# A change to a kernel

A Trainium2 kernel in Tile. Each change is traced through the code before it is run; then its result is given, and at the end why.

## The inputs

From the reference program:

~~~python
D_MODEL = 1024
BATCH = 1
SEQ = 128
DEPTH = 1
DEC_BATCH = 1
DEC_SEQ = 2048
PAST_LEN = 128
GRID_W = 64
N_ATT_HEADS = 8
HEAD_DIM = 64
ATT_WIDTH = N_ATT_HEADS * HEAD_DIM
ATT_SCALE = HEAD_DIM ** -0.5
WIN_ROWS = 8
WIN_COLS = 16
LRU_WIDTH = D_MODEL // 2
LRU_BLOCKS = 8
LRU_BLOCK = LRU_WIDTH // LRU_BLOCKS
CONV_W = 4
CONV_LEFT = 2
LRU_C = 8.0
MIX_WIDTH = ATT_WIDTH + LRU_WIDTH
IN_COLS = 3 * ATT_WIDTH + 2 * LRU_WIDTH
D_FF = -(-8 * D_MODEL // (3 * 256)) * 256
EPS = 1e-6
NEG_INF = -1e30
kernel_name = 'hybrid_natten_rglru_diffusion_step'
_drawn_inputs = setup_inputs
def setup_inputs(seed: int = 0) -> dict:
    key = jax.random.key(seed)
    ks = jax.random.split(key, 32)
    def nrm(k, shape, scale):
        return jax.random.normal(k, shape, jnp.float32) * scale
    u = jax.random.uniform(ks[16], (DEPTH, 2, LRU_WIDTH), jnp.float32, 0.9, 0.999)
    return {
        'x_prompt': nrm(ks[0], (BATCH, SEQ, D_MODEL), 1.0),
        'x_sample': nrm(ks[1], (DEC_BATCH, DEC_SEQ, D_MODEL), 1.0),
        'cache_k': nrm(ks[2], (DEC_BATCH, DEPTH, PAST_LEN, N_ATT_HEADS, HEAD_DIM), 1.0),
        'cache_v': nrm(ks[3], (DEC_BATCH, DEPTH, PAST_LEN, N_ATT_HEADS, HEAD_DIM), 1.0),
        'state_lru': nrm(ks[4], (DEC_BATCH, DEPTH, 2, LRU_WIDTH), 0.5),
        'c': nrm(ks[5], (DEC_BATCH, D_MODEL), 1.0),
        'c_ctx': nrm(ks[6], (D_MODEL,), 1.0),
        'w_mod': nrm(ks[7], (DEPTH, D_MODEL, 6 * D_MODEL), 0.5 * D_MODEL ** -0.5),
        'b_mod': nrm(ks[8], (DEPTH, 6 * D_MODEL), 0.02),
        'norm1': 1.0 + nrm(ks[9], (DEPTH, D_MODEL), 0.02),
        'norm2': 1.0 + nrm(ks[10], (DEPTH, D_MODEL), 0.02),
        'w_in': nrm(ks[11], (DEPTH, D_MODEL, IN_COLS), D_MODEL ** -0.5),
        'w_out': nrm(ks[12], (DEPTH, MIX_WIDTH, D_MODEL), MIX_WIDTH ** -0.5),
        'rpb': nrm(ks[13], (DEPTH, N_ATT_HEADS, 2 * WIN_ROWS - 1, 2 * WIN_COLS - 1), 0.1),
        'conv_w': nrm(ks[14], (DEPTH, CONV_W, LRU_WIDTH), CONV_W ** -0.5),
        'conv_b': nrm(ks[15], (DEPTH, LRU_WIDTH), 0.02),
        'lru_a': jnp.log(u) - jnp.log1p(-u),
        'lru_wr': nrm(ks[17], (DEPTH, 2, LRU_BLOCKS, LRU_BLOCK, LRU_BLOCK), LRU_BLOCK ** -0.5),
        'lru_br': nrm(ks[18], (DEPTH, 2, LRU_WIDTH), 0.02),
        'lru_wi': nrm(ks[19], (DEPTH, 2, LRU_BLOCKS, LRU_BLOCK, LRU_BLOCK), LRU_BLOCK ** -0.5),
        'lru_bi': nrm(ks[20], (DEPTH, 2, LRU_WIDTH), 0.02),
        'w_gate': nrm(ks[21], (DEPTH, D_MODEL, D_FF), D_MODEL ** -0.5),
        'w_up': nrm(ks[22], (DEPTH, D_MODEL, D_FF), D_MODEL ** -0.5),
        'w_down': nrm(ks[23], (DEPTH, D_FF, D_MODEL), D_FF ** -0.5),
        'norm_final': 1.0 + nrm(ks[24], (D_MODEL,), 0.02),
    }
def setup_inputs(seed=0):
    import zlib
    import numpy as np
    out = dict(_drawn_inputs(seed))
    spreads = {}
    factors = {'cache_k': 3.859,
     'cache_v': 3.146,
     'state_lru': 8.0,
     'norm1': 2.896,
     'norm2': 8.0,
     'rpb': 8.0,
     'lru_br': 8.0,
     'lru_bi': 8.0,
     'norm_final': 2.852}
    for name, (base, spread) in spreads.items():
        noise = np.random.default_rng([zlib.crc32(name.encode()), seed]).standard_normal(out[name].shape)
        drawn = base * np.exp(spread * noise) if base else spread * noise
        out[name] = __import__('jax').numpy.asarray(drawn.astype(out[name].dtype))
    for name, factor in factors.items():
        out[name] = (out[name] * factor).astype(out[name].dtype)
    return out
~~~

## The kernel

This version passes the check below. Parts that the changes do not touch are left out, as marked.

~~~python
from contextlib import ExitStack
import concourse.bass as bass
import concourse.tile as tile
from concourse import mybir
F32 = mybir.dt.float32
F32R = mybir.dt.float32r
BF16 = mybir.dt.bfloat16
AF = mybir.ActivationFunctionType
OP = mybir.AluOpType
PSUM = bass.MemoryType.PSUM
DRAM = bass.MemoryType.DRAM
D = 1024
NTOK = 2176
NT = 17
KT = 8
NFF = 22
EPS = 1e-6
NEG = -1e30
P_C, P_N1, P_N2, P_CW, P_CB, P_LA, P_BR, P_BI, P_ST, NP = 0, 16, 24, 32, 48, 52, 60, 68, 76, 84
ROWS = [(0, 12, 4, 0), (4, 16, 0, 1), (12, 16, 0, 1), (20, 12, 0, 2)]
COLS = [(0, 24, 8, 0), (8, 32, 0, 1), (24, 32, 0, 1), (40, 24, 0, 2)]
UPCHUNKS = [list(range(6, 12)), list(range(12, 17)), list(range(0, 6))]
T_ROWS = [12, 16, 12]
T_COLS = [24, 32, 24]
def mask_offsets():
    off, o = {}, 0
    for rt in range(3):
        for ct in range(3):
            off[rt, ct] = o
            o += T_ROWS[rt] * T_COLS[ct]
    return off, o
MOFF, MW = mask_offsets()
def f32(ap):
    return ap.bitcast(F32)
def spans(tiles, i, j):
    out = []
    for n, t in enumerate(tiles):
        a, b = max(i, 128 * n), min(j, 128 * n + 128)
        if a < b:
            c = 128 * t + a - 128 * n
            if out and out[-1][2] + out[-1][1] - out[-1][0] == c:
                out[-1] = (out[-1][0], b - i, out[-1][2])
            else:
                out.append((a - i, b - i, c))
    return out
class Body:
    def __init__(self, tc, A):
        self.tc, self.nc, self.A = tc, tc.nc, A
        self.late = []
    def pool(self, name, side=None, space=None):
        kw = dict(name=name, bufs=1, reuse_waits="tile")
        if side is not None:
            kw["side"] = side
        if space is not None:
            kw["space"] = space
            if space == DRAM:
                kw.pop("reuse_waits")
        return self.tc.alloc_tile_pool(**kw)
    def store(self, dst, src):
        self.late.append((dst, src))
    def step(self):
        for dst, src in self.late:
            self.nc.sync.dma_start(dst, src)
        self.late = []
    def b1(self):
        return self.ps.tile([128, 512], F32, name="b1", bufs=4)
    def b2(self):
        return self.ps.tile([128, 1024], F32, name="b2", bufs=2)
    def mm(self):
        return self.ps.tile([128, 512], F32, name="mm", bufs=4)
    def ax(self):
        return self.ps.tile([128, 512], F32, name="ax", bufs=4)
    def split(self, hi, lo, src, he, le):
        if he == "act":
            self.nc.scalar.activation(hi, src, AF.Copy)
        elif he == "dve":
            self.nc.vector.tensor_copy(hi, src)
        else:
            self.nc.gpsimd.tensor_scalar(hi, src, 1.0, 0.0, op0=OP.mult, op1=OP.add)
        e = self.nc.vector if le == "dve" else self.nc.gpsimd
        e.tensor_sub(lo, src, f32(hi))
    def weight(self, pool, src, tag, rawtag, bufs, he, le, rawbufs=2, width=1024):
        raw = pool.tile([128, width], F32, name=rawtag, bufs=rawbufs)
        self.nc.sync.dma_start(raw, src)
        hi = pool.tile([128, width], F32R, name=tag + "h", bufs=bufs)
        lo = pool.tile([128, width], F32R, name=tag + "l", bufs=bufs)
        self.split(hi, lo, raw, he, le)
        return hi, lo
    def rstd(self, pool, x, junk):
        nc = self.nc
        ss = pool.tile([128, 4], F32, name="ss", bufs=3)
        nc.scalar.activation(junk, x, AF.Square, accum_out=ss[:, 0:1])
        nc.gpsimd.tensor_scalar(ss[:, 1:2], ss[:, 0:1], 1.0 / D, EPS, op0=OP.mult, op1=OP.add)
        nc.gpsimd.tensor_tensor(ss[:, 2:3], ss[:, 1:2], self.mhalf, op=OP.pow)
        return ss[:, 2:3]
    def setup(self):
# ... lines 97 to 100 left out
        self.qh = dp.tile([4, 128, NTOK], F32R, name="qh_s")
        self.ql = dp.tile([4, 128, NTOK], F32R, name="ql_s")
        self.ks = dp.tile([8, 128, 2304], F32R, name="ks_s")
        self.vr = dp.tile([2048, 512], F32, name="vr_s")
        self.vs = dp.tile([4, 8, 128, 512], F32, name="vs_s")
        self.vctx = dp.tile([128, 512], F32, name="vctx_s")
        self.lrs = dp.tile([4, 128, 4, NTOK], F32, name="lrs_s")
        self.mix = dp.tile([8, 128, NTOK], F32, name="mix_s")
        self.x2s = dp.tile([NT, 128, D], F32, name="x2_s")
        self.acts = dp.tile([NFF, 128, NTOK], F32, name="act_s")
        self.gs = dp.tile([4, 1024], F32, name="g_s")
        self.h2s = dp.tile([8, 128, NTOK], F32, name="h2_s")
        self.tzs = dp.tile([8, 128, 512], F32, name="tz_s")
        self.prm = cp.tile([128, NP], F32, name="prm")
        nc.sync.dma_start(self.prm, A["prm"])
        self.ident = cp.tile([128, 128], F32, name="ident")
        nc.sync.dma_start(self.ident, A["ident"])
        self.mhalf = cp.tile([128, 1], F32, name="mhalf")
        nc.vector.memset(self.mhalf, -0.5)
        self.A1 = cp.tile([128, 8, 2], F32, name="A1")
        self.B1 = cp.tile([128, 8, 2], F32, name="B1")
        self.A2 = cp.tile([128, 8, 2], F32, name="A2")
        self.B2 = cp.tile([128, 8, 2], F32, name="B2")
        self.st = cp.tile([128, 8], F32, name="st")
        self.bstate = cp.tile([128, 4], F32, name="bstate")
        self.c8 = cp.tile([128, 8], F32, name="c8")
        self.nc8 = cp.tile([128, 8], F32, name="nc8")
        self.c16 = cp.tile([128, 8], F32, name="c16")
        self.carry = cp.tile([128, 4], F32, name="carry")
        self.sc = cp.tile([128, 8, 32], F32, name="sc")
    def silu_c(self):
        nc = self.nc
        nc.vector.memset(self.sc, 0.0)
        for r in range(2):
            nc.scalar.activation(self.sc[:, :, r], self.prm[:, P_C + 8 * r:P_C + 8 * r + 8], AF.Silu)
    def adaln_load(self, b, k, wp):
        t = []
        for h in range(2):
            wm = wp.tile([128, 1024], F32, name="wm", bufs=4)
            self.nc.sync.dma_start(wm, self.A["w_mod"][128 * k:128 * k + 128,
                                                       2048 * b + 1024 * h:2048 * b + 1024 * h + 1024])
            t.append(wm)
        return t
    def adaln_part(self, ps, wm, k, first, last):
        for g in range(4):
            self.nc.tensor.matmul(ps[32 * g:32 * g + 32, :], self.sc[:, k, :],
                                  wm[g // 2][:, 512 * (g % 2):512 * (g % 2) + 512], start=first, stop=last)
    def adaln_steps(self, b, wp, ep, M):
        bm = ep.tile([128, 640], F32, name="eg", bufs=3)[:, :512]
# ... lines 150 to 169 left out
    def columns(self, M):
        t = self.ax()
        for j in range(4):
            self.nc.tensor.transpose(t[:, 128 * j:128 * j + 128], M[:, 128 * j:128 * j + 128], self.ident)
        return t.rearrange("p (j g r) -> p j g r", j=4, g=4)
    def shift_cols(self, dst, t, g0):
        for g in range(2):
            self.nc.vector.tensor_copy(dst[:, 4 * g:4 * g + 4, :], t[:, :, g0 + g, 0:2])
    def scale_cols(self, dst, t, g0, norm):
        for g in range(2):
            n = self.prm[:, norm + 4 * g:norm + 4 * g + 4]
            self.nc.vector.scalar_tensor_tensor(dst[:, 4 * g:4 * g + 4, :], t[:, :, g0 + g, 0:2], 1.0,
                                                n[:, :, None].to_broadcast([128, 4, 2]),
                                                op0=OP.add, op1=OP.mult)
    def keep_row(self, i, M, g0, r):
        for h in range(2):
            row = 32 * (g0 + h) + r
            self.store(self.gs[i:i + 1, 512 * h:512 * h + 512], M[row:row + 1, :])
    def grow(self, dst, i):
        s = self.gs[i:i + 1, :]
        self.nc.sync.dma_start(dst, bass.AP(tensor=s.tensor, offset=s.offset, ap=[[0, 128], [1, D]]))
    def decay(self, wp):
        nc = self.nc
        a = self.prm[:, P_LA:P_LA + 8]
        e = wp.tile([128, 8], F32, name="dk_e")
        z = wp.tile([128, 8], F32, name="dk_z")
        z2 = wp.tile([128, 8], F32, name="dk_z2")
        s = wp.tile([128, 8], F32, name="dk_s")
# ... lines 198 to 216 left out
    def normed(self, xp, x, bufs):
        xh = xp.tile([128, D], F32, name="xh", bufs=bufs)
        rs = self.rstd(xp, x, xh)
        self.nc.vector.tensor_scalar(xh, x, rs, None, op0=OP.mult)
        return xh
    def transposed(self, xh, psum, evac):
        for i in range(2):
            t = psum()
            for k in range(4):
                self.nc.tensor.transpose(t[:, 128 * k:128 * k + 128],
                                         xh[:, 512 * i + 128 * k:512 * i + 128 * k + 128], self.ident)
            evac(4 * i, t.rearrange("p (k n) -> p k n", k=4))
    def modulate_steps(self, xh, dst, Am, Bm, r, psum):
        nc = self.nc
        parts = []
        self.transposed(xh, psum, lambda k, t: parts.append((k, t)))
        yield
        for k, t in parts:
            nc.vector.tensor_mul(dst[:, k:k + 4], t, Am[:, k:k + 4, r:r + 1].to_broadcast([128, 4, 128]))
        nc.gpsimd.tensor_add(dst, dst, Bm[:, :, r:r + 1].to_broadcast([128, KT, 128]))
    def phase1(self):
# ... lines 238 to 240 left out
        hp = self.pool("p1")
        self.lp = lp = self.pool("lru")
        wp = ep = hp
        self.Mg = hp.tile([128, 512], F32, name="Mg")
# ... lines 245 to 247 left out
        R, W = {}, {}
        def raw_weights(i):
            if i < len(seq):
                R[i] = wp.tile([128, 1024], F32, name="wr", bufs=3)
                nc.sync.dma_start(R[i], A["win"][seq[i]])
        def weights(i):
            if i < len(seq):
                hi = wp.tile([128, 1024], F32R, name="wh", bufs=3)
                lo = wp.tile([128, 1024], F32R, name="wl", bufs=3)
                self.split(hi, lo, R.pop(i), "dve", "gp")
                W[i] = hi, lo
        def load_x(t):
            x = xp.tile([128, D], F32, name="x", bufs=2)
            nc.sync.dma_start(x, A["x"][128 * t:128 * t + 128, :])
            return x
        self.silu_c()
        hf = xp.tile([128, KT, 640], F32, name="hf")
        M0 = ep.tile([128, 640], F32, name="eg", bufs=3)[:, :512]
        bm = ep.tile([128, 640], F32, name="eg", bufs=3)[:, :512]
        ps = self.ax()
        xt, wm, xh = {}, {}, {}
        def turn0(t):
            x = xt.pop(t)
            rs = self.rstd(xp, x, xp.tile([128, D], F32, name="xh", bufs=1))
            nc.vector.tensor_scalar(x, x, rs, None, op0=OP.mult)
            self.transposed(x, self.mm, lambda i, z: nc.scalar.activation(
                hf[:, i:i + 4, 128 * t:128 * t + 128], z, AF.Copy))
        def load_w(k):
            wm[k] = self.adaln_load(0, k, xp)
# ... lines 277 to 301 left out
        self.gwh = lp.tile([128, 16, 128], F32R, name="gwh")
        self.gwl = lp.tile([128, 16, 128], F32R, name="gwl")
        graw = []
        for i in range(2):
            graw.append(xp.tile([128, 1024], F32, name="wm", bufs=4))
            nc.sync.dma_start(graw[i], A["gw"][i])
        def gate_weights(i):
            self.split(self.gwh[:, 8 * i:8 * i + 8].rearrange("p a b -> p (a b)"),
                       self.gwl[:, 8 * i:8 * i + 8].rearrange("p a b -> p (a b)"), graw[i], "act", "gp")
        def cached_keys():
            ck = ep.tile([128, 640], F32, name="eg", bufs=3)[:, :512]
            nc.sync.dma_start(ck, A["ckT"])
            ckh = ep.tile([128, 640], F32R, name="eh", bufs=2)[:, :512]
            ckl = ep.tile([128, 640], F32R, name="el", bufs=2)[:, :512]
            self.split(ckh, ckl, ck, "act", "dve")
            for p in range(4):
                self.store_k(p, ckh[:, 128 * p:128 * p + 128], ckl[:, 128 * p:128 * p + 128], 2048, 128)
        def split_chunk(c):
            n = 640 if c == 0 else 512
            hi, lo = [], []
            for k in range(KT):
                h = hp.tile([128, 640], F32R, name=f"hh{k}")
                l = hp.tile([128, 640], F32R, name=f"hl{k}")
# ... lines 325 to 338 left out
        for c in range(4):
# ... lines 340 to 356 left out
            if c < 3:
                xl, xs = [], []
                for j, t in enumerate(chunks[c + 1]):
# ... lines 360 to 362 left out
                    def turn(xs=xs, j=j, c=c):
                        if j == 0:
                            hfs[c + 1] = xp.tile([128, KT, 640], F32, name="hf")
                        hfn = hfs[c + 1]
                        g = self.modulate_steps(xs.pop(0), hfn[:, :, 128 * j:128 * j + 128], self.A1, self.B1, 0,
                                                self.ax)
                        next(g)
                        xs.append(g)
# ... lines 371 to 393 left out
            if c == 3:
                def early():
                    xp.release()
                    self.att_early()
                def early_b():
                    lp.release()
                    self.att_more()
# ... lines 401 to 430 left out
                    def pend(c=c, vps=vps, m=m):
                        if m == 3:
                            for j, t in enumerate(chunks[c]):
                                self.v_out(ep, t, vps[j])
# ... lines 435 to 442 left out
                    def pend(c=c, i=i, m=m, ps=ps, pcs=pcs, n=n):
                        if i < 4:
                            self.xb_out(lp, c, m, ps, pcs)
                        elif i < 8:
                            self.q_out(ep, c, m, ps, pcs)
                        elif i < 12:
                            self.k_out(ep, c, m, ps, pcs)
                        else:
                            self.y_out(ep, c, m, ps, pcs, n)
# ... lines 452 to 463 left out
    def toeplitz(self, h, qrs):
        r = self.A["rpb"]
        for qr in qrs:
            src = bass.AP(tensor=r.tensor, offset=r.offset + h * 23 * 47 + (7 - qr) * 47,
                          ap=[[1, 16], [47, 16], [1, 32]])
            self.nc.sync.dma_start(self.tzs[h, 16 * qr:16 * qr + 16].rearrange("p (i j) -> p i j", j=32), src)
    def q_out(self, ep, c, m, ps, pcs):
        nc = self.nc
        qh = ep.tile([128, 640], F32R, name="eh", bufs=2)
        ql = ep.tile([128, 640], F32R, name="el", bufs=2)
        qf = ep.tile([128, 640], F32, name="eg", bufs=3)
# ... lines 475 to 490 left out
    def store_k(self, m, h, l, col, n):
        nc = self.nc
        d = f32(self.ks[2 * m:2 * m + 2].rearrange("h p c -> (h p) c"))
        s = slice(col, col + n)
        hs = d[0:64, s]
        self.store(bass.AP(tensor=hs.tensor, offset=hs.offset, ap=[[192 * 2304, 2], [2304, 64], [1, n]]),
                          f32(h))
        self.store(d[64:192, s], f32(l))
    def k_out(self, ep, c, m, ps, pcs):
        nc = self.nc
        kh = ep.tile([128, 640], F32R, name="eh", bufs=2)
        kl = ep.tile([128, 640], F32R, name="el", bufs=2)
# ... lines 503 to 505 left out
        if c == 0:
            kc = ep.tile([128, 128], F32, name="kc")
# ... lines 508 to 513 left out
    def v_out(self, ep, t, ps):
        nc = self.nc
        v = ep.tile([128, 640], F32, name="eg", bufs=3)[:, :512]
        nc.scalar.activation(v, ps, AF.Copy)
        if t == 0:
            nc.sync.dma_start(self.A["v"], v)
            nc.sync.dma_start(self.vctx, v)
            return
        nc.sync.dma_start(self.vr[128 * (t - 1):128 * t, :], v)
    def v_window(self, G, w):
        c0, wc = COLS[w][:2]
        src = self.vr.rearrange("(r c) d -> r c d", c=64)[4 * G:4 * G + 4, c0:c0 + wc]
        self.nc.sync.dma_start(self.vs[w, G, 0:4 * wc].rearrange("(r c) d -> r c d", c=wc), src)
    def xb_out(self, lp, c, m, ps, pcs):
        nc = self.nc
        x = lp.tile([128, 648], F32, name=f"xb{m}")
# ... lines 530 to 543 left out
        if c < 3:
            h = lp.tile([128, 4], F32, name=f"halo{m}", bufs=2)
            nc.vector.tensor_copy(h, last)
            self.halo[m] = h
    def y_out(self, ep, c, m, ps, pcs, n):
        nc = self.nc
        g = ep.tile([128, 640], F32, name="eg", bufs=3)
        for p, (i, j) in zip(ps, pcs):
            nc.scalar.activation(g[:, i:j], p[:, :j - i], AF.Gelu_apprx_tanh)
        s0 = 0 if c == 0 else 128 + 512 * c
        self.store(self.lrs[m, :, 3, s0:s0 + n], g[:, :n])
    def lru(self, c, m):
# ... lines 556 to 563 left out
        xc = lp.tile([128, 640], F32, name="xc", bufs=2)
# ... lines 565 to 573 left out
        xh = lp.tile([128, 640], F32R, name="xch")
        xl = lp.tile([128, 640], F32R, name="xcl")
# ... lines 576 to 578 left out
        def products(d, g):
            wi = (m * 2 + d) * 2 + g
            ps[g] = []
            for i, j in pcs:
                p = self.ax()
                for n, (a, b) in enumerate(((self.gwh, xh), (self.gwh, xl), (self.gwl, xh))):
                    nc.tensor.matmul(p[:, :j - i], a[:, wi, :], b[:, i:j], start=(n == 0), stop=(n == 2))
                ps[g].append(p)
        def sigmoids(d, g):
            dst = lp.tile([128, 640], F32, name="rg" if g == 0 else "ig", bufs=2)
            (rt if g == 0 else it)[d] = dst
            col = (P_BR if g == 0 else P_BI) + 4 * d + m
            for p, (i, j) in zip(ps[g], pcs):
                nc.scalar.activation(dst[:, i:j], p[:, :j - i], AF.Sigmoid, bias=prm[:, col:col + 1])
        def inputs(d):
            nc.gpsimd.tensor_mul(it[d][:, :L], it[d][:, :L], xc[:, :L])
# ... lines 595 to 604 left out
        for d in range(2):
            col = 4 * d + m
            a = at[d] = lp.tile([128, 640], F32, name="ag", bufs=2)
            nc.scalar.activation(a[:, :L], rt[d][:, :L], AF.Exp, scale=self.c8[:, col:col + 1])
            s = lp.tile([128, 640], F32, name="sg", bufs=2)
# ... lines 610 to 620 left out
        h = lp.tile([128, 640], F32, name="sg", bufs=2)
# ... lines 622 to 635 left out
    def backward(self, bp):
# ... lines 637 to 639 left out
        T = {}
        def load(i):
            if i < len(seq):
                m, s0, n = seq[i]
                T[i] = bp.tile([128, 4, 512], F32, name="bk", bufs=3)
                nc.sync.dma_start(T[i][:, :, :n], self.lrs[m, :, :, s0:s0 + n])
# ... lines 646 to 664 left out
    def split_wo(self, pool, raw, k):
        h = pool.tile([128, D], F32R, name=f"woh{k}")
        l = pool.tile([128, D], F32R, name=f"wol{k}")
        self.split(h, l, raw, "act", "dve")
        self.wo[k] = (h, l)
    def att_early(self):
        nc, A = self.nc, self.A
        self.ta = tp = self.pool("atta", side="right")
        self.K, self.TZ, self.Q, self.Q2, self.V = {}, {}, {}, {}, {}
        self.msk = tp.tile([128, MW], BF16, name="msk")
        nc.sync.dma_start(self.msk, A["msk"])
        self.vc = tp.tile([128, 512], F32, name="vc")
        nc.sync.dma_start(self.vc, A["cv"])
        self.vx = tp.tile([128, 512], F32, name="vx")
        nc.sync.dma_start(self.vx, self.vctx)
    def att_more(self):
        self.te = self.pool("attb", side="right")
        self.load_bias(0)
        self.load_rows(0, 0)
    def load_bias(self, p):
        for h in range(2):
            T = self.TZ[p, h] = self.te.tile([128, 16, 32], F32, name="tz", bufs=4)
            self.nc.sync.dma_start(T.rearrange("p i j -> p (i j)"), self.tzs[2 * p + h])
    def load_keys(self, p):
        for h in range(2):
            k = self.K[p, h] = self.ta.tile([128, 2304], F32R, name=f"k{h}", bufs=2)
            self.nc.sync.dma_start(f32(k), f32(self.ks[2 * p + h]))
    def load_rows(self, p, rb):
        nc, tp = self.nc, self.te
        ctx = rb == 4
        c0, nq = 512 * rb, 128 if ctx else 512
        for h in range(2):
            q = self.Q[p, rb, h] = tp.tile([128, 512], F32R, name=f"q{h}", bufs=3)
# ... lines 698 to 700 left out
        q = self.Q2[p, rb] = tp.tile([128, 512], F32R, name="q2", bufs=3)
        nc.sync.dma_start(f32(q[:, :nq]), f32(self.ql[p, :, c0:c0 + nq]))
        if not ctx:
            row0, nr = ROWS[rb][:2]
            for G in range(row0 // 4, (row0 + nr) // 4):
                if (p, G) not in self.V:
                    v = self.V[p, G] = tp.tile([128, 4, 128], F32, name="vg", bufs=9)
# ... lines 708 to 710 left out
    def phase2(self):
# ... lines 712 to 719 left out
        bts = [tp.tile([128, 640], F32, name=f"bt{i}") for i in range(4)]
# ... lines 721 to 745 left out
        def geom(blk):
            p, rb, cb = blk
            if rb == 4:
                return 512, 0, 128
            nr, wc = ROWS[rb][1], COLS[cb][1]
            return 512 - nr * wc, nr // 4, 4 * wc
        P, SM, PT, T2 = {}, {}, {}, {}
        def scores(u):
# ... lines 754 to 761 left out
            S = self.b2()
# ... lines 763 to 771 left out
            P[u] = tp.tile([128, 640], F32, name="pt", bufs=5)
            SM[u] = tp.tile([128, 4], F32, name="sm", bufs=6)
# ... lines 774 to 776 left out
        def probs(u):
            off = geom(u[0])[0]
            x, sm = P[u][:, off:640], SM[u]
            nc.scalar.activation(x, x, AF.Exp, bias=sm[:, 0:1], scale=-1.0, accum_out=sm[:, 1:2])
            nc.vector.reciprocal(sm[:, 2:3], sm[:, 1:2])
            nc.gpsimd.tensor_scalar(x, x, sm[:, 2:3], 0.0, op0=OP.mult, op1=OP.add)
        def probs_T(u):
# ... lines 784 to 786 left out
            T = PT[u] = tp.tile([128, 640], F32, name="pT", bufs=4)
# ... lines 788 to 801 left out
        def values(blk):
            p, rb, cb = blk
            off, ng, w4 = geom(blk)
            O = self.b1()
            T = [PT.pop((blk, h)) for h in range(2)]
# ... lines 807 to 815 left out
            if (p, rb) not in MO:
                MO[p, rb] = tp.tile([128, 512], F32, name="mo", bufs=3)
# ... lines 818 to 826 left out
        def rest():
            yield from self.backward(bp)
            nc.sync.dma_start(A["st"], self.st)
            yield
            ks, raw = (4, 5, 6, 7, 0), {}
            for i in range(len(ks) + 1):
                if i < len(ks):
                    raw[i] = bp.tile([128, 4, 512], F32, name="bk", bufs=3)[:, 0:2].rearrange("p a b -> p (a b)")
                    nc.sync.dma_start(raw[i], A["w_out"][128 * ks[i]:128 * ks[i] + 128, :])
                if i:
                    self.split_wo(self.wop, raw.pop(i - 1), ks[i - 1])
                yield
        rest = rest()
        units = [(b, h) for b in blocks for h in range(2)]
        nu = len(units)
        LA = 3
# ... lines 843 to 887 left out
    def opened(self):
        self.oe = self.pool("ope")
        self.M, self.raw = {}, {}
    def load_mix(self, t):
        raw = self.raw[t] = self.oe.tile([128, KT, 128], F32, name="mr")
        self.nc.sync.dma_start(raw, self.mix[:, :, 128 * t:128 * t + 128].rearrange("k p n -> p k n"))
    def split_mix(self, t):
        mh = self.oe.tile([128, KT, 128], F32R, name="mh", bufs=2)
        ml = self.oe.tile([128, KT, 128], F32R, name="ml", bufs=2)
        self.split(mh, ml, self.raw.pop(t), "act", "dve")
        self.M[t] = mh, ml
    def phase3a(self):
# ... lines 900 to 902 left out
        M, X = self.M, {}
        self.load_mix(tiles[0])
        self.hp = self.pool("hpa", side="right")
        self.sg = self.pool("stg", side="right")
        op = self.pool("op", side="right")
        raw = {k: op.tile([128, D], F32, name="x", bufs=3) for k in (1, 2, 3)}
# ... lines 909 to 914 left out
        g1 = [op.tile([128, D], F32, name=f"g1{r}") for r in range(2)]
        for r in range(2):
            self.grow(g1[r], r)
        def load_x(t):
            X[t] = op.tile([128, D], F32, name="x", bufs=3)
            nc.sync.dma_start(X[t], A["x"][128 * t:128 * t + 128, :])
        def product(t):
# ... lines 922 to 933 left out
            x2 = op.tile([128, D], F32, name="x2", bufs=2)
# ... lines 935 to 940 left out
        def norm(t, xh):
            r = 1 if t == 0 else 0
            h2 = op.tile([128, KT, 128], F32, name="h2", bufs=2)
            for _ in self.modulate_steps(xh, h2, self.A2, self.B2, r, self.b1):
                pass
            self.store(self.h2s[:, :, 128 * t:128 * t + 128].rearrange("k p n -> p k n"), h2)
        load_x(tiles[0])
        prev = None
        for i, t in enumerate(tiles):
            self.step()
            if i + 1 < NT:
                load_x(tiles[i + 1])
                self.split_mix(tiles[i + 1])
            if i + 2 < NT:
                self.load_mix(tiles[i + 2])
            xh = product(t)
            if prev is not None:
                norm(*prev)
            prev = t, xh
            if i == 14:
                self.early_ffn()
# ... lines 962 to 967 left out
    def stage_tokens(self, tiles):
        half = 64 * len(tiles)
        c0 = 128 * tiles[0]
        x = {}
        for i in range(2):
            for j in range(2):
                t = self.sg.tile([128, 4, 384], F32, name=f"st{i}{j}")
                src = self.h2s[4 * i:4 * i + 4, :, c0 + half * j:c0 + half * j + half]
                self.nc.sync.dma_start(t[:, :, :half], src.rearrange("k p n -> p k n"))
                x[i, j] = t[:, :, :half]
        return half, x
    def early_sums(self, st):
        half, x = st
        t = self.sg.tile([128, 4, 384], F32, name="stt")[:, :, :half]
        self.nc.gpsimd.tensor_sub(t, x[0, 1], x[0, 0])
        x["T1"] = t
        self.nc.gpsimd.tensor_sub(x[0, 1], x[1, 1], x[0, 1])
    def token_operand(self, st, op, pool):
        nc = self.nc
        half, x = st
        src = {0: (0, 0), 1: "T1", 2: (0, 0), 3: (1, 1), 4: (0, 1), 5: (1, 0), 6: (1, 0)}[op]
        if op == 2:
            nc.vector.tensor_sub(x[0, 0], x[1, 1], x["T1"])
        if op == 6:
            nc.gpsimd.tensor_sub(x[1, 0], x[1, 0], x[0, 0])
        hi = pool.tile([128, 4, 384], F32R, name=f"b{op}h")
        lo = pool.tile([128, 4, 384], F32R, name=f"b{op}l")
        self.split(hi[:, :, :half], lo[:, :, :half], x[src], "act", "dve")
        self.B[op] = hi, lo
    def early_ffn(self):
        self.B = {}
        self.first = self.stage_tokens(UPCHUNKS[0])
        self.wraw = {}
        for n in range(2):
            self.load_pair(n)
        self.early_sums(self.first)
        for op in range(2):
            self.token_operand(self.first, op, self.hp)
    def load_pair(self, n):
        if n >= 66:
            return
        p, w = n % 22 // 2, ("wg", "wu")[n % 2]
        self.wraw[n] = []
        for i in range(2):
            t = self.hp.tile([128, D], F32, name="wr", bufs=4)
            self.nc.sync.dma_start(t, self.A[w][2 * p + i])
            self.wraw[n].append(t)
    def phase4(self):
        nc = self.nc
        self.ps = self.pool("psum4", space=PSUM)
        fp = self.pool("ffn")
        for op in range(2, 7):
            self.token_operand(self.first, op, fp)
        W, SM = {}, {}
        nj = 66 * 7
        LA = 7
        def sums(j):
            if j >= nj:
                return
            n, pos = divmod(j, 7)
            if pos not in (1, 2, 3, 4):
                return
            r1, r2 = self.wraw[n]
            a11, a12, a21, a22 = r1[:, :512], r1[:, 512:], r2[:, :512], r2[:, 512:]
            t = SM[j] = fp.tile([128, 512], F32, name="su", bufs=4)
            if pos == 1:
                nc.vector.tensor_add(t, a21, a22)
            elif pos == 2:
                nc.vector.tensor_sub(t, SM[j - 1], a11)
            elif pos == 3:
                nc.vector.tensor_sub(t, a12, SM[j - 1])
            else:
                nc.vector.tensor_sub(t, a11, a21)
        def make(j):
            if j >= nj:
                return
            n, pos = divmod(j, 7)
            r1, r2 = self.wraw[n]
            src = {0: r1[:, :512], 5: r1[:, 512:], 6: r2[:, 512:]}.get(pos)
            hi = fp.tile([128, 512], F32R, name="wh", bufs=9)
            lo = fp.tile([128, 512], F32R, name="wl", bufs=9)
            self.split(hi, lo, SM[j] if src is None else src, "act", "dve" if pos in (0, 5) else "gp")
            W[j] = hi, lo
            if pos == 6:
                self.wraw.pop(n)
                self.load_pair(n + 2)
        for j in range(LA):
            sums(j)
            make(j)
        sums(LA)
        for c, tiles in enumerate(UPCHUNKS):
            half = 64 * len(tiles)
            c0 = 128 * tiles[0]
            G = {}
            nxt = None
            for q in range(22):
                n = 22 * c + q
                up = q % 2
                if q == 4 and c < 2:
                    nxt = self.stage_tokens(UPCHUNKS[c + 1])
                if q == 8 and c < 2:
                    self.early_sums(nxt)
                if c == 2 and q == 2:
                    self.sg.release()
                    self.down_early()
                P = {}
                O = [fp.tile([128, 768], F32, name="ua" if up else "gt", bufs=2) for _ in range(2)]
                for pos in range(7):
                    self.step()
                    j = 7 * n + pos
                    sums(j + LA + 1)
                    make(j + LA)
                    ps = P[pos] = self.ps.tile([128, 512], F32, name="pp", bufs=8)[:, :half]
                    ah, al = W.pop(j)
                    bh, bl = self.B[pos]
                    for k in range(4):
                        s = slice(128 * k, 128 * k + 128)
                        nc.tensor.matmul(ps, ah[:, s], bh[:, k, :half], start=(k == 0), stop=False)
                        nc.tensor.matmul(ps, ah[:, s], bl[:, k, :half], start=False, stop=False)
                        nc.tensor.matmul(ps, al[:, s], bh[:, k, :half], start=False, stop=(k == 3))
                    if nxt is not None and q == 21:
                        self.token_operand(nxt, pos, self.hp if pos < 2 else fp)
                    lo, hi = slice(0, half), slice(half, 2 * half)
                    if pos == 0:
                        s1 = fp.tile([128, 384], F32, name="s1", bufs=2)[:, :half]
                        nc.scalar.activation(s1, ps, AF.Copy)
                    elif pos == 2:
                        u = fp.tile([128, 384], F32, name="u", bufs=2)[:, :half]
                        nc.vector.tensor_add(u, ps, s1)
                        nc.vector.tensor_add(O[0][:, hi], P[1], u)
                    elif pos == 3:
                        nc.vector.tensor_add(O[0][:, hi], ps, O[0][:, hi])
                    elif pos == 4:
                        nc.vector.tensor_add(u, ps, u)
                        nc.vector.tensor_add(O[1][:, hi], P[1], u)
                        self.gated(up, G, O, 1, half, 2 * half)
                    elif pos == 5:
                        nc.vector.tensor_add(O[0][:, lo], ps, s1)
                        self.gated(up, G, O, 0, 0, 2 * half)
# ... lines 1107 to 1113 left out
                if not up:
                    G = O
# ... lines 1116 to 1118 left out
    def gated(self, up, G, O, i, a, b):
        if up:
            self.nc.gpsimd.tensor_mul(O[i][:, a:b], O[i][:, a:b], G[i][:, a:b])
        else:
            self.nc.scalar.activation(O[i][:, a:b], O[i][:, a:b], AF.Silu)
    def make_down(self, pool, n, le):
        hi = pool.tile([128, D], F32R, name="wdh", bufs=self.nwd[pool])
        lo = pool.tile([128, D], F32R, name="wdl", bufs=self.nwd[pool])
        self.split(hi, lo, self.wraw.pop(("d", n)), "act", le)
        self.WD[n] = hi, lo
    def load_down(self, n):
        if n < NFF:
            t = self.wraw["d", n] = self.hp.tile([128, D], F32, name="wr", bufs=4)
            self.nc.sync.dma_start(t, self.A["wd"][128 * n:128 * n + 128, :])
    def down_early(self):
        self.ep = self.pool("wde", side="right")
        self.WD, self.nwd = {}, {self.ep: 3}
    def phase5(self):
        nc, A = self.nc, self.A
        self.ps = self.pool("psum5", space=PSUM)
        fp = self.pool("down")
        self.nwd[fp] = 10
        hp = self.hp
        def pool_of(n):
            return self.ep if n in (0, 1, 2, 13, 14, 15) else fp
        RA, X2, H = {}, {}, {}
        units = [(r, t) for r in range(2) for t in range(NT)]
        pairs = [(r, t) for r in range(2) for t in range(0, NT, 2)]
        def load_act(i):
            if i < len(pairs):
                r, t = pairs[i]
                n = 128 if t == NT - 1 else 256
                a = RA[r, t // 2] = fp.tile([128, 11, 256], F32, name="ar", bufs=2)
                nc.sync.dma_start(a[:, :, :n],
                                  self.acts[11 * r:11 * r + 11, :, 128 * t:128 * t + n].rearrange("f p n -> p f n"))
        def load_x2(u):
            if u < len(units):
                r, t = units[u]
                X2[u] = fp.tile([128, D], F32, name="x2", bufs=2)
                nc.sync.dma_start(X2[u], self.x2s[t])
        def split_act(u):
            if u < len(units):
                r, t = units[u]
                raw = RA[r, t // 2][:, :, 128 * (t % 2):128 * (t % 2) + 128]
                hi = hp.tile([128, 4, 384], F32R, name=f"b{u % 2}h").rearrange("p a b -> p (a b)")[:, :1408]
                lo = hp.tile([128, 4, 384], F32R, name=f"b{u % 2}l").rearrange("p a b -> p (a b)")[:, :1408]
                hi, lo = (z.rearrange("p (f n) -> p f n", f=11) for z in (hi, lo))
                self.split(hi, lo, raw, "act", "dve")
                H[u] = hi, lo
                if t % 2 or t == NT - 1:
                    load_act(pairs.index((r, t - t % 2)) + 2)
        for n in range(4):
            self.load_down(n)
        load_act(0)
        g2 = [fp.tile([128, D], F32, name=f"g2{r}") for r in range(2)]
        for n in range(3):
            self.make_down(self.ep, n, "gp")
            self.load_down(n + 4)
        split_act(0)
        load_x2(0)
        nf = fp.tile([128, D], F32, name="nf")
        nfa = A["nf"]
        for n in range(3, 13):
            self.make_down(fp, n, "gp" if n % 3 else "dve")
            self.load_down(n + 4)
            if n == 6:
                self.grow(g2[0], 2)
                self.grow(g2[1], 3)
            if n == 8:
                nc.sync.dma_start(nf, bass.AP(tensor=nfa.tensor, offset=nfa.offset, ap=[[0, 128], [1, D]]))
                load_act(1)
        for u, (r, t) in enumerate(units):
            self.step()
            split_act(u + 1)
            load_x2(u + 1)
            ps = self.b2()
            ah, al = H.pop(u)
            for i in range(11):
                wh, wl = self.WD[11 * r + i]
                for j in range(2):
                    s = slice(512 * j, 512 * j + 512)
                    nc.tensor.matmul(ps[:, s], ah[:, i], wh[:, s], start=(i == 0), stop=False)
                    nc.tensor.matmul(ps[:, s], ah[:, i], wl[:, s], start=False, stop=False)
                for j in range(2):
                    s = slice(512 * j, 512 * j + 512)
                    nc.tensor.matmul(ps[:, s], al[:, i], wh[:, s], start=False, stop=(i == 10))
                if r == 0 and t == NT - 1 and i < 9:
                    n = 13 + i
                    self.make_down(pool_of(n), n, "gp" if n % 2 else "dve")
                    self.load_down(n + 4)
            tmp = fp.tile([128, D], F32, name="tm", bufs=2)
# ... lines 1210 to 1263 left out
    def cols(a):
        a = np.asarray(a)
        return np.moveaxis(a.reshape(a.shape[:-1] + (-1, 128)), -1, 0).reshape(128, -1)
    def blocks(w):
        return np.stack([w[:, i:i + 128].reshape(8, 128, 128).transpose(1, 0, 2).reshape(128, 1024)
                         for i in range(0, w.shape[1], 128)])
# ... lines 1270 to 1302 left out
OUTS = {"y": (NTOK, D), "kT": (512, 128), "v": (128, 512), "st": (128, 8)}
def build(arrays, upto=9):
    import concourse.bacc as bacc
    nc = bacc.Bacc("TRN2", target_bir_lowering=False, num_devices=1)
    A = {k: nc.dram_tensor(f"in_{k}", v.shape, F32 if v.dtype.itemsize == 4 else BF16, kind="ExternalInput").ap() for k, v in arrays.items()}
    for k, s in OUTS.items():
        A[k] = nc.dram_tensor(f"out_{k}", s, F32, kind="ExternalOutput").ap()
    with tile.TileContext(nc) as tc:
        with tc.manual_schedule():
            Body(tc, A).run(upto)
    return nc
def kernel(**inputs):
    from concourse.bass_utils import run_bass_kernel_spmd
    arrays = arrange(inputs)
    nc = build(arrays)
    r = run_bass_kernel_spmd(nc, [{f"in_{k}": v for k, v in arrays.items()}], core_ids=[0]).results[0]
    y = r["out_y"]
    k = r["out_kT"].reshape(512, 128).T.reshape(1, 1, 128, 8, 64)
    v = r["out_v"].reshape(1, 1, 128, 8, 64)
    st = r["out_st"].reshape(128, 2, 4).transpose(1, 2, 0).reshape(1, 1, 2, 512)
    return y[:128].reshape(1, 128, 1024), y[128:].reshape(1, 2048, 1024), k, v, st
~~~

## The check

Each version is built for the chip and then run in the instruction-level simulator with its race detector on. The run must end, and the outputs must be finite and agree with the reference within bounds. A version can fail by a data race, a semaphore race, a deadlock, NaN or inf, wrong values, a read of memory that it has not written, or a refusal by the build. The simulator fills memory that was never written with NaN and refuses most reads of bytes that still belong to an earlier tile. Tile gives a tile its slot at its first write; tiles of one tag take their slots in the order in which the code first writes them, while other ready work may be reordered; a deadlock over slots is found when the kernel is built.

## Change 1, to the kernel above

~~~diff
--- before.py
+++ after.py
@@ -957,8 +957,14 @@
             if prev is not None:
                 norm(*prev)
             prev = t, xh
+            if i == 9:
+                early = self.early_ffn()
+            if i >= 9:
+                next(early, None)
             if i == 14:
-                self.early_ffn()
+                self.early_sums(self.first)
+            elif i > 14:
+                self.token_operand(self.first, i - 15, self.hp)
         norm(*prev)
         self.step()
         op.release()
@@ -968,43 +974,49 @@
     def stage_tokens(self, tiles):
         half = 64 * len(tiles)
         c0 = 128 * tiles[0]
-        x = {}
-        for i in range(2):
-            for j in range(2):
-                t = self.sg.tile([128, 4, 384], F32, name=f"st{i}{j}")
-                src = self.h2s[4 * i:4 * i + 4, :, c0 + half * j:c0 + half * j + half]
-                self.nc.sync.dma_start(t[:, :, :half], src.rearrange("k p n -> p k n"))
-                x[i, j] = t[:, :, :half]
-        return half, x
+        st = half, {}
+        for i, j in ((0, 0), (1, 0), (0, 1), (1, 1)):
+            t = self.sg.tile([128, 4, 384], F32, name=f"st{i}{j}")
+            src = self.h2s[4 * i:4 * i + 4, :, c0 + half * j:c0 + half * j + half]
+            self.nc.sync.dma_start(t[:, :, :half], src.rearrange("k p n -> p k n"))
+            st[1][i, j] = t[:, :, :half]
+            yield st
     def early_sums(self, st):
         half, x = st
         t = self.sg.tile([128, 4, 384], F32, name="stt")[:, :, :half]
         self.nc.gpsimd.tensor_sub(t, x[0, 1], x[0, 0])
         x["T1"] = t
         self.nc.gpsimd.tensor_sub(x[0, 1], x[1, 1], x[0, 1])
+    def token_sum(self, st, op):
+        half, x = st
+        if op == 1:
+            self.nc.vector.tensor_sub(x[0, 0], x[1, 1], x["T1"])
+        elif op == 3:
+            self.nc.gpsimd.tensor_sub(x[0, 0], x[1, 0], x[0, 0])
     def token_operand(self, st, op, pool):
-        nc = self.nc
         half, x = st
-        src = {0: (0, 0), 1: "T1", 2: (0, 0), 3: (1, 1), 4: (0, 1), 5: (1, 0), 6: (1, 0)}[op]
-        if op == 2:
-            nc.vector.tensor_sub(x[0, 0], x[1, 1], x["T1"])
-        if op == 6:
-            nc.gpsimd.tensor_sub(x[1, 0], x[1, 0], x[0, 0])
+        src = ((0, 0), "T1", (0, 0), (1, 1), (0, 1), (1, 0), (0, 0))[op]
         hi = pool.tile([128, 4, 384], F32R, name=f"b{op}h")
         lo = pool.tile([128, 4, 384], F32R, name=f"b{op}l")
-        self.split(hi[:, :, :half], lo[:, :, :half], x[src], "act", "dve")
+        self.split(hi[:, :, :half], lo[:, :, :half], x[src], "act", "gp" if op in (1, 5) else "dve")
         self.B[op] = hi, lo
     def early_ffn(self):
-        self.B = {}
-        self.first = self.stage_tokens(UPCHUNKS[0])
-        self.wraw = {}
+        self.B, self.wraw = {}, {}
+        g = self.stage_tokens(UPCHUNKS[0])
         for n in range(2):
-            self.load_pair(n)
-        self.early_sums(self.first)
-        for op in range(2):
-            self.token_operand(self.first, op, self.hp)
+            self.first = next(g)
+            yield
+        self.load_pair(0)
+        yield
+        for n in range(2):
+            self.first = next(g)
+            yield
+        self.load_pair(1)
+        yield
     def load_pair(self, n):
         if n >= 66:
+            for i in range(2):
+                self.load_down(2 * n - 132 + i)
             return
         p, w = n % 22 // 2, ("wg", "wu")[n % 2]
         self.wraw[n] = []
@@ -1016,8 +1028,6 @@
         nc = self.nc
         self.ps = self.pool("psum4", space=PSUM)
         fp = self.pool("ffn")
-        for op in range(2, 7):
-            self.token_operand(self.first, op, fp)
         W, SM = {}, {}
         nj = 66 * 7
         LA = 7
@@ -1051,10 +1061,13 @@
             if pos == 6:
                 self.wraw.pop(n)
                 self.load_pair(n + 2)
+        sums(1)
         for j in range(LA):
-            sums(j)
+            sums(j + 2)
             make(j)
-        sums(LA)
+            if 0 < j < 6:
+                self.token_sum(self.first, j)
+                self.token_operand(self.first, j + 1, fp)
         for c, tiles in enumerate(UPCHUNKS):
             half = 64 * len(tiles)
             c0 = 128 * tiles[0]
@@ -1064,7 +1077,8 @@
                 n = 22 * c + q
                 up = q % 2
                 if q == 4 and c < 2:
-                    nxt = self.stage_tokens(UPCHUNKS[c + 1])
+                    for nxt in self.stage_tokens(UPCHUNKS[c + 1]):
+                        pass
                 if q == 8 and c < 2:
                     self.early_sums(nxt)
                 if c == 2 and q == 2:
@@ -1075,7 +1089,7 @@
                 for pos in range(7):
                     self.step()
                     j = 7 * n + pos
-                    sums(j + LA + 1)
+                    sums(j + LA + 2)
                     make(j + LA)
                     ps = P[pos] = self.ps.tile([128, 512], F32, name="pp", bufs=8)[:, :half]
                     ah, al = W.pop(j)
@@ -1085,7 +1099,10 @@
                         nc.tensor.matmul(ps, ah[:, s], bh[:, k, :half], start=(k == 0), stop=False)
                         nc.tensor.matmul(ps, ah[:, s], bl[:, k, :half], start=False, stop=False)
                         nc.tensor.matmul(ps, al[:, s], bh[:, k, :half], start=False, stop=(k == 3))
+                    if c == 2 and q == 21:
+                        self.down_first(pos)
                     if nxt is not None and q == 21:
+                        self.token_sum(nxt, pos)
                         self.token_operand(nxt, pos, self.hp if pos < 2 else fp)
                     lo, hi = slice(0, half), slice(half, 2 * half)
                     if pos == 0:
@@ -1133,24 +1150,41 @@
     def down_early(self):
         self.ep = self.pool("wde", side="right")
         self.WD, self.nwd = {}, {self.ep: 3}
+        self.RA = {0: self.ep.tile([128, 11, 128], F32, name="ar0")}
+    def load_act(self, pool, u, r, t, n):
+        if u:
+            self.RA[u] = pool.tile([128, 11, 256], F32, name="ar", bufs=2)
+        self.nc.sync.dma_start(self.RA[u][:, :, :n],
+                               self.acts[11 * r:11 * r + 11, :, 128 * t:128 * t + n].rearrange("f p n -> p f n"))
+    def split_act(self, u, raw):
+        hi, lo = (self.hp.tile([128, 4, 384], F32R, name=f"b{u % 2}{z}").rearrange("p a b -> p (a b)")[:, :1408]
+                  .rearrange("p (f n) -> p f n", f=11) for z in "hl")
+        self.split(hi, lo, raw, "act", "dve")
+        self.H[u] = hi, lo
+    def down_first(self, pos):
+        if pos == 0:
+            self.load_act(None, 0, 0, 0, 128)
+            self.H = {}
+        elif pos == 2:
+            self.split_act(0, self.RA[0])
+        elif pos > 2 and pos < 6:
+            self.make_down(self.ep, pos - 3, "dve")
+            self.load_down(pos + 1)
     def phase5(self):
         nc, A = self.nc, self.A
         self.ps = self.pool("psum5", space=PSUM)
         fp = self.pool("down")
         self.nwd[fp] = 10
-        hp = self.hp
-        def pool_of(n):
-            return self.ep if n in (0, 1, 2, 13, 14, 15) else fp
-        RA, X2, H = {}, {}, {}
+        RA, X2, H = self.RA, {}, self.H
         units = [(r, t) for r in range(2) for t in range(NT)]
-        pairs = [(r, t) for r in range(2) for t in range(0, NT, 2)]
-        def load_act(i):
-            if i < len(pairs):
-                r, t = pairs[i]
-                n = 128 if t == NT - 1 else 256
-                a = RA[r, t // 2] = fp.tile([128, 11, 256], F32, name="ar", bufs=2)
-                nc.sync.dma_start(a[:, :, :n],
-                                  self.acts[11 * r:11 * r + 11, :, 128 * t:128 * t + n].rearrange("f p n -> p f n"))
+        loads = [(1, 128)] + [(u, 128 if units[u][1] == NT - 1 else 256)
+                              for u in range(2, 2 * NT) if units[u][1] % 2 == 0]
+        nload = [0]
+        def load_act():
+            if nload[0] < len(loads):
+                u, n = loads[nload[0]]
+                nload[0] += 1
+                self.load_act(fp, u, *units[u], n)
         def load_x2(u):
             if u < len(units):
                 r, t = units[u]
@@ -1158,38 +1192,30 @@
                 nc.sync.dma_start(X2[u], self.x2s[t])
         def split_act(u):
             if u < len(units):
-                r, t = units[u]
-                raw = RA[r, t // 2][:, :, 128 * (t % 2):128 * (t % 2) + 128]
-                hi = hp.tile([128, 4, 384], F32R, name=f"b{u % 2}h").rearrange("p a b -> p (a b)")[:, :1408]
-                lo = hp.tile([128, 4, 384], F32R, name=f"b{u % 2}l").rearrange("p a b -> p (a b)")[:, :1408]
-                hi, lo = (z.rearrange("p (f n) -> p f n", f=11) for z in (hi, lo))
-                self.split(hi, lo, raw, "act", "dve")
-                H[u] = hi, lo
-                if t % 2 or t == NT - 1:
-                    load_act(pairs.index((r, t - t % 2)) + 2)
-        for n in range(4):
-            self.load_down(n)
-        load_act(0)
+                first = u if u in RA else u - 1
+                self.split_act(u, RA[first][:, :, 128 * (u - first):128 * (u - first) + 128])
+                if first < u or (first, 128) in loads:
+                    load_act()
+        def pool_of(n):
+            return self.ep if n in (0, 1, 2, 13, 14, 15) else fp
         g2 = [fp.tile([128, D], F32, name=f"g2{r}") for r in range(2)]
-        for n in range(3):
-            self.make_down(self.ep, n, "gp")
-            self.load_down(n + 4)
-        split_act(0)
-        load_x2(0)
         nf = fp.tile([128, D], F32, name="nf")
         nfa = A["nf"]
+        load_act()
         for n in range(3, 13):
-            self.make_down(fp, n, "gp" if n % 3 else "dve")
+            self.make_down(fp, n, "gp" if n % 2 else "dve")
             self.load_down(n + 4)
-            if n == 6:
-                self.grow(g2[0], 2)
-                self.grow(g2[1], 3)
-            if n == 8:
-                nc.sync.dma_start(nf, bass.AP(tensor=nfa.tensor, offset=nfa.offset, ap=[[0, 128], [1, D]]))
-                load_act(1)
+            if n == 10:
+                split_act(1)
+        load_x2(0)
+        self.grow(g2[0], 2)
+        self.grow(g2[1], 3)
+        load_act()
+        nc.sync.dma_start(nf, bass.AP(tensor=nfa.tensor, offset=nfa.offset, ap=[[0, 128], [1, D]]))
         for u, (r, t) in enumerate(units):
             self.step()
-            split_act(u + 1)
+            if u:
+                split_act(u + 1)
             load_x2(u + 1)
             ps = self.b2()
             ah, al = H.pop(u)
~~~

### Trace

1. Hunks in order.
- phase3a: `early_ffn` becomes a generator started at `i == 9`. `early_sums` runs at 14, operands 0 and 1 at 15 and 16 (pool `hp`, tags b0h..b1l).
- `stage_tokens`: yields after each DMA, order st00, st10, st01, st11.
- `token_sum` is new. Operand 6 now reads slot (0,0), and the low parts of operands 1 and 5 go to GpSimd.
- `load_pair` for n >= 66 loads wd tiles into tag wr.
- phase4: `sums` leads by one more; operands 2..6 are interleaved with `make`.
- `down_early` adds ar0 (11·128·4 = 5632 B). `down_first` runs at c = 2, q = 21.
- phase5: `load_act`, `split_act`, `RA` and `H` move to self; the load list is rebuilt.

2. Are the h2s rows written before the earlier reads? A tile normed at trip i+1 is flushed by `self.step()` at trip i+2, so trip 9 sees stores of `tiles[0..7]` and trip 12 those of `tiles[0..10]`. UPCHUNKS[0] is 6..11, half = 384. Trips 9 and 10 read columns 768..1151 (tiles 6..8); trips 12 and 13 read tiles 9..11. The order of `tiles` is in left-out lines. With token tiles in ascending order from 1, `tiles[7]` is 8 and `tiles[10]` is 11, which is exactly what each read needs; the pause at trip 11 (`load_pair(0)`) fits that. The printed lines show no contradiction, but this is not proved.

3. Generator trips: 9 -> st00, 10 -> st10, 11 -> pair 0, 12 -> st01, 13 -> st11, 14 -> pair 1. `early_sums` follows in trip 14 with all four keys present, because `yield st` hands out one shared dict. Trips 15 and 16 call `next(early, None)`, which gives None. `self.B` and `self.wraw` are set at trip 9, before use. Two pairs fill the four wr slots.

4. Do the sums keep their values? Formerly op2 = x11 − T1, op5 = x10, op6 = x10 − (x11 − T1). In phase4, j = 1 writes x00 = x11 − T1 (operand 0 was split at trip 15), then operand 2 reads x00. j = 2: operand 3 is x11. j = 3: x00 = x10 − x00, after operand 2's split in program order; operand 4 is x01. j = 4: operand 5 is x10, never modified now. j = 5: operand 6 is x00. All equal the old values. At q = 21, pos 0 splits x00 before pos 1 overwrites it, pos 2 reads x00, pos 3 rewrites it, pos 6 reads it. Correct. The in-place subtraction names identical addresses for output and second input, and every operand is SBUF, legal for GpSimd.

5. `for nxt in self.stage_tokens(...)`: nxt ends as the full tuple. The single-slot st tiles are rewritten at q = 4, after operand 6's split. For c = 2, nxt stays None.

6. `sums` lead. The prologue runs sums(1), then sums(2..8); sums(0) was a no-op. Steady j = 0: sums(9) is n = 1, pos 2, and reads SM[8], already made. Last trips return on `j >= nj`. The su tag has 4 slots: a new tile at 7(n+1)+pos reuses that of 7n+pos, whose last reader make(7n+pos) was issued earlier, since sums lead make by only 2. wraw[n+1] exists: make(7n−1) loaded it. W holds j..j+7, eight of nine slots. No wait points forward.

7. wd loads. `load_pair(66)` comes from make(454), at j = 447 (q = 19, pos 6), giving d0 and d1 after pair 64 was popped. `load_pair(67)` comes at q = 20, pos 6: d2, d3. At q = 21, pos 3, 4, 5 make 0, 1, 2 and load 4, 5, 6. phase5 makes 3..12 and loads 7..16. No index is missed or loaded twice.

8. Does `down_first` overwrite a live operand? `split_act(0)` at pos 2 writes b0h and b0l; B[0]'s last reader is the matmuls of pos 0 in the same n = 65. `split_act(1)` in phase5 writes b1, last read at pos 1. Shapes: 4·384 = 1536, cut to 1408 = 11·128, matching ar0. `self.H = {}` precedes at pos 0.

9. Are acts[0:11] for tile 0 written by then? Token tile 0 belongs to chunk c = 2. The store lines are left out. Each p yields two feature tiles; if stored as 2p and 2p+1, f = 10 comes from p = 5 (q = 11), flushed within a step or two. The read at q = 21 then follows. The index is not visible.

10. Load list in phase5: (1,128), then u = 2, 4, ..., 16 (16 has 128), 17, 19, ..., 33 (33 has 128). Each `units[u]` unpacks to r, t. First trips: load 1; split(1) loads 2; a further call loads 4 into the slot of 1. u = 1 splits 2 with no load; u = 2 splits 3 from RA[2] at offset 128 and loads 6. Middle: split(15) loads 17, split(16) loads 19, since (16,128) is listed. split(17) finds RA[17]; split(18) loads 21. Last: split(30) loads 33, split(32) finds the list empty, split(33) finds RA[33]. Two ar tiles live at most. Unit 0 skips splitting, its successor being done at n == 10.

11. Space. In phase4, sg was 5·6144 = 30720 B; ep is 6·4096 + 5632 = 30208 B, so it fits the freed hole. In phase5 the printed tiles are: wd 81920, ar 22528, x2 8192, g2 8192, nf 4096, tm 8192, together 133120; hp 16384 + 24576 = 40960; ep 30208; constants about 2368. That is 206656 B. The Trainium skill's SBUF page gives about 208 KiB usable, so about 6,200 B remain for left-out tiles. The total cannot be formed, yet nothing printed exceeds it.

12. Engine neighbours: the new GpSimd splits and the DVE splits of wd 0..2 depend only on earlier instructions. Removed blocks carried no hand-written waits, and Tile derives waits from accesses. The late-store flush `self.step()` still heads every pos and every unit. PSUM tags and matmul flags are untouched.

13. Weighing. No printed line shows a fault: values, slots and indices close. The riskiest access is the trip-9 h2s read, which matches an ascending order exactly; next is phase5's space with 5632 B more. Step 8's b0 reuse closes on `bh, bl = self.B[pos]` having run at pos 0. The forecast is a pass, with doubt resting on unseen lines.

Verdict before the run: it passes the check (chance of passing: 77 in 100).

### Result

The version passed the check.

## Why change 1 passed

A near version produced NaN or inf:

~~~text
NonfiniteError: h2_s_73 has 131072 nan elements, 66.66666666666666%
~~~

From that version to this one (the hunks that bear on the fault; 4 others are left out):

~~~diff
--- before.py
+++ after.py
@@ -976,5 +976,5 @@
         c0 = 128 * tiles[0]
         st = half, {}
-        for i, j in ((0, 0), (0, 1), (1, 1), (1, 0)):
+        for i, j in ((0, 0), (1, 0), (0, 1), (1, 1)):
             t = self.sg.tile([128, 4, 384], F32, name=f"st{i}{j}")
             src = self.h2s[4 * i:4 * i + 4, :, c0 + half * j:c0 + half * j + half]
@@ -1004,12 +1004,18 @@
         self.B, self.wraw = {}, {}
         g = self.stage_tokens(UPCHUNKS[0])
-        for n in range(4):
+        for n in range(2):
             self.first = next(g)
             yield
+        self.load_pair(0)
+        yield
         for n in range(2):
-            self.load_pair(n)
+            self.first = next(g)
             yield
+        self.load_pair(1)
+        yield
     def load_pair(self, n):
         if n >= 66:
+            for i in range(2):
+                self.load_down(2 * n - 132 + i)
             return
         p, w = n % 22 // 2, ("wg", "wu")[n % 2]
~~~

The tightest place is the early read of `h2s`. `norm(*prev)` in trip i treats `tiles[i-1]`, and `self.step()` issues its store at the head of trip i+1, so trip i may read only `tiles[0..i-2]`. A read issued in program before its store gets whatever lies there; Tile cannot put a later store ahead of it.

The near version staged (0,0), (0,1), … in four consecutive trips. With the staging begun at trip 9, as in this version, trip 10 loaded st01: columns 1152..1535, tiles 9..11, when stores reached only `tiles[8]`. The message fits exactly: 4·128·384 = 196608 elements, of which 131072 = 4·128·256 are NaN, so two tiles of three were unwritten and one was present. With `tiles` ascending from 1, the present one is tile 9, `tiles[8]`, and tiles 10 and 11 were missing; the message itself gives only the count.

In this version `for i, j in ((0, 0), (1, 0), (0, 1), (1, 1))` spends trips 9 and 10 on tiles 6..8, and `self.load_pair(0)` followed by `yield` uses trip 11. The st01 load falls in trip 12, where `tiles[10]`, tile 11, has been stored. Without that pause trip 11 would still lack tile 11 (not run). The deciding rule comes from the code's order and the check's NaN fill.

On a chip. No chip run of this version is shown, and a pass in the simulator leaves that open.

The trace in hindsight. Step 2 decided it: it derived that trip 9 sees `tiles[0..7]` and trip 12 `tiles[0..10]`, and found both just enough. Recounted, the trip numbers, the element ranges, the load list, the wd indices and the 206656 B total stand. 

Step 2 rested on the left-out order of `tiles`, taken as ascending from 1; the near run's one present tile at trip 10 agrees with that, and the pass shows that every tile each load covers had been stored by then, though not the whole order. Step 9 rested on the left-out `acts` store and step 11 on an incomplete sum; the pass settles both for the simulator. Step 13 named the trip-9 read, while the near version broke at the trip-10 read of st01; both belong to the staging that step 2 examined.

To carry over. When loads of a scratch buffer are moved earlier into the loop that fills it through delayed stores, list for each trip the last tile whose store has been issued and compare it with the last tile each load covers.
